# Rotary query tiles of the MLA branch: how the gain and rotary product is taken from PSUM, and how the turned rows reach their partitions

A Trainium2 kernel in raw Bass, reviewed for correctness before it was run.

## The reference

~~~python
import jax
import jax.numpy as jnp
from jax import lax
import numpy as np
D_MODEL = 1024
BATCH = 1
SEQ = 512
DEPTH = 2
N_META = 16
BLOCK = 128
EPS = 1e-6
FOX_HEADS = 8
FOX_HEAD_DIM = 64
MLA_HEADS = 8
MLA_Q_RANK = 256
MLA_KV_RANK = 128
MLA_NOPE_DIM = 64
MLA_ROPE_DIM = 32
MLA_V_DIM = 64
ROPE_THETA = 10000.0
SWA_Q_HEADS = 8
SWA_KV_HEADS = 2
SWA_HEAD_DIM = 64
WINDOW = 128
N_BRANCH = 3
BRANCH_WIDTH = FOX_HEADS * FOX_HEAD_DIM
D_FF = 2816
CONV_WIDTH = 3
IN_SPLITS = (FOX_HEADS * FOX_HEAD_DIM, FOX_HEADS * FOX_HEAD_DIM, FOX_HEADS * FOX_HEAD_DIM, FOX_HEADS,
             MLA_Q_RANK, MLA_KV_RANK, MLA_ROPE_DIM,
             SWA_Q_HEADS * SWA_HEAD_DIM, SWA_KV_HEADS * SWA_HEAD_DIM, SWA_KV_HEADS * SWA_HEAD_DIM,
             N_BRANCH * D_MODEL)
IN_WIDTH = sum(IN_SPLITS)
kernel_name = 'hybrid_fox_mla_swa_convffn'
def rms_norm(x, g):
    xf = x.astype(jnp.float32)
    y = xf * lax.rsqrt(jnp.mean(xf * xf, axis=-1, keepdims=True) + EPS)
    return (y * g.astype(jnp.float32)).astype(x.dtype)
def rope(x, pos):
    half = x.shape[-1] // 2
    freqs = ROPE_THETA ** (-jnp.arange(half, dtype=jnp.float32) / half)
    ang = pos.astype(jnp.float32)[:, None] * freqs[None, :]
    cos = jnp.cos(ang)[:, None, :]
    sin = jnp.sin(ang)[:, None, :]
    xf = x.astype(jnp.float32)
    x1, x2 = xf[..., :half], xf[..., half:]
    return jnp.concatenate([x1 * cos - x2 * sin, x2 * cos + x1 * sin], axis=-1).astype(x.dtype)
def alibi_slopes(n_heads):
    return jnp.exp2(-8.0 * jnp.arange(1, n_heads + 1, dtype=jnp.float32) / n_heads)
def causal_block_attention(q, k, v, log_decay=None):
    B, L, H, dk = q.shape
    M = N_META
    nb = (L - M) // BLOCK
    scale = dk ** -0.5
    pos = jnp.arange(L)
    def attend(qb, qpos, kk, vv, kpos, qdec=None, kdec=None):
        s = jnp.einsum('bqhd,bkhd->bhqk', qb, kk, preferred_element_type=jnp.float32) * scale
        if qdec is not None:
            s = s + jnp.swapaxes(qdec, 1, 2)[..., :, None] - jnp.swapaxes(kdec, 1, 2)[..., None, :]
        s = jnp.where(kpos[None, :] <= qpos[:, None], s, -jnp.inf)
        p = jax.nn.softmax(s, axis=-1).astype(vv.dtype)
        return jnp.einsum('bhqk,bkhd->bqhd', p, vv)
    qb = q[:, M:].reshape(B, nb, BLOCK, H, dk).swapaxes(0, 1)
    posb = pos[M:].reshape(nb, BLOCK)
    if log_decay is not None:
        meta = attend(q[:, :M], pos[:M], k[:, :M], v[:, :M], pos[:M], log_decay[:, :M], log_decay[:, :M])
        decb = log_decay[:, M:].reshape(B, nb, BLOCK, H).swapaxes(0, 1)
        real = lax.map(lambda a: attend(a[0], a[1], k, v, pos, a[2], log_decay), (qb, posb, decb))
    else:
        meta = attend(q[:, :M], pos[:M], k[:, :M], v[:, :M], pos[:M])
        real = lax.map(lambda a: attend(a[0], a[1], k, v, pos), (qb, posb))
    real = real.swapaxes(0, 1).reshape(B, L - M, H, v.shape[-1])
    return jnp.concatenate([meta, real], axis=1)
def sliding_window_attention(q, k, v, sinks, slopes):
    B, L, Hq, d = q.shape
    Hkv = k.shape[2]
    G = Hq // Hkv
    M = N_META
    nb = (L - M) // BLOCK
    scale = d ** -0.5
    q = q.reshape(B, L, Hkv, G, d)
    sinks = sinks.astype(jnp.float32).reshape(Hkv, G)
    slopes = slopes.reshape(Hkv, G, 1, 1)
    def attend(qq, kk, vv, valid, dist):
        s = jnp.einsum('...qhgd,...khd->...hgqk', qq, kk, preferred_element_type=jnp.float32) * scale - slopes * dist
        s = jnp.where(valid, s, -jnp.inf)
        sink = jnp.broadcast_to(sinks[:, :, None, None], s.shape[:-1] + (1,))
        p = jax.nn.softmax(jnp.concatenate([s, sink], axis=-1), axis=-1)[..., :-1].astype(vv.dtype)
        return jnp.einsum('...hgqk,...khd->...qhgd', p, vv)
    mpos = jnp.arange(M)
    mdist = (mpos[:, None] - mpos[None, :]).astype(jnp.float32)
    meta = attend(q[:, :M], k[:, :M], v[:, :M], mdist >= 0, mdist)
    def band(t):
        tr = t[:, M:].reshape(B, nb, BLOCK, Hkv, d)
        prev = jnp.concatenate([jnp.zeros_like(tr[:, :1]), tr[:, :-1]], axis=1)
        meta_t = jnp.broadcast_to(t[:, None, :M], (B, nb, M, Hkv, d))
        return jnp.concatenate([meta_t, prev, tr], axis=2)
    blk = jnp.arange(nb)
    qpos = M + blk[:, None] * BLOCK + jnp.arange(BLOCK)[None, :]
    band_pos = M + (blk[:, None] - 1) * BLOCK + jnp.arange(2 * BLOCK)[None, :]
    band_dist = qpos[:, :, None] - band_pos[:, None, :]
    band_ok = (band_pos[:, None, :] >= M) & (band_dist >= 0) & (band_dist < WINDOW)
    meta_dist = qpos[:, :, None] - mpos[None, None, :]
    valid = jnp.concatenate([jnp.ones((nb, BLOCK, M), dtype=bool), band_ok], axis=-1)
    dist = jnp.concatenate([meta_dist, band_dist], axis=-1).astype(jnp.float32)
    qr = q[:, M:].reshape(B, nb, BLOCK, Hkv, G, d)
    real = attend(qr, band(k), band(v), valid[:, None, None], dist[:, None, None])
    return jnp.concatenate([meta.reshape(B, M, Hq, d), real.reshape(B, L - M, Hq, d)], axis=1)
def mixer_block(h, norm1_g, w_in, fox_forget_b, fox_q_g, fox_k_g, mla_q_a_g, mla_w_q_up, mla_kv_a_g,
                mla_w_kv_up, mla_q_g, mla_k_g, swa_q_g, swa_k_g, swa_sinks, w_branch, w_o):
    B, L, _ = h.shape
    pos = jnp.arange(L)
    xn = rms_norm(h, norm1_g)
    proj = xn @ w_in
    offsets = [int(o) for o in np.cumsum(IN_SPLITS)[:-1]]
    fq, fk, fv, ff, cq, ckv, krope, sq, sk, sv, gates = jnp.split(proj, offsets, axis=-1)
    fq = rms_norm(fq.reshape(B, L, FOX_HEADS, FOX_HEAD_DIM), fox_q_g)
    fk = rms_norm(fk.reshape(B, L, FOX_HEADS, FOX_HEAD_DIM), fox_k_g)
    fv = fv.reshape(B, L, FOX_HEADS, FOX_HEAD_DIM)
    log_decay = jnp.cumsum(jax.nn.log_sigmoid((ff + fox_forget_b).astype(jnp.float32)), axis=1)
    out_a = causal_block_attention(fq, fk, fv, log_decay)
    q = (rms_norm(cq, mla_q_a_g) @ mla_w_q_up).reshape(B, L, MLA_HEADS, MLA_NOPE_DIM + MLA_ROPE_DIM)
    q = rms_norm(q, mla_q_g)
    q = jnp.concatenate([q[..., :MLA_NOPE_DIM], rope(q[..., MLA_NOPE_DIM:], pos)], axis=-1)
    kv = (rms_norm(ckv, mla_kv_a_g) @ mla_w_kv_up).reshape(B, L, MLA_HEADS, MLA_NOPE_DIM + MLA_V_DIM)
    k_nope, v_mla = kv[..., :MLA_NOPE_DIM], kv[..., MLA_NOPE_DIM:]
    k = jnp.concatenate([k_nope, jnp.broadcast_to(krope[:, :, None, :], (B, L, MLA_HEADS, MLA_ROPE_DIM))], axis=-1)
    k = rms_norm(k, mla_k_g)
    k = jnp.concatenate([k[..., :MLA_NOPE_DIM], rope(k[..., MLA_NOPE_DIM:], pos)], axis=-1)
    out_b = causal_block_attention(q, k, v_mla)
    sq = rms_norm(sq.reshape(B, L, SWA_Q_HEADS, SWA_HEAD_DIM), swa_q_g)
    sk = rms_norm(sk.reshape(B, L, SWA_KV_HEADS, SWA_HEAD_DIM), swa_k_g)
    sv = sv.reshape(B, L, SWA_KV_HEADS, SWA_HEAD_DIM)
    out_c = sliding_window_attention(sq, sk, sv, swa_sinks, alibi_slopes(SWA_Q_HEADS))
    branches = jnp.stack([out_a.reshape(B, L, BRANCH_WIDTH), out_b.reshape(B, L, BRANCH_WIDTH),
                          out_c.reshape(B, L, BRANCH_WIDTH)], axis=2)
    g = jax.nn.sigmoid(gates.reshape(B, L, N_BRANCH, D_MODEL))
    y = jnp.einsum('blnc,ncd->blnd', branches, w_branch)
    merged = jnp.sum(g * y, axis=2)
    return h + merged @ w_o
def conv_ffn(h, norm2_g, w_up, conv_w, conv_b, w_down):
    L = h.shape[1]
    u = rms_norm(h, norm2_g) @ w_up
    up = jnp.pad(u, ((0, 0), (CONV_WIDTH - 1, 0), (0, 0)))
    c = conv_b
    for i in range(CONV_WIDTH):
        c = c + conv_w[i] * up[:, i:i + L]
    gate, val = jnp.split(c, 2, axis=-1)
    return h + (jax.nn.silu(gate) * val) @ w_down
def setup_inputs(seed: int = 0) -> dict:
    key = jax.random.key(seed)
    ks = jax.random.split(key, 23)
    f32 = jnp.float32
    nrm = lambda k, shape, s: jax.random.normal(k, shape, f32) * s
    gain = lambda k, shape: 1.0 + 0.1 * jax.random.normal(k, shape, f32)
    return {
        'x': nrm(ks[0], (BATCH, SEQ, D_MODEL), 1.0),
        'meta_tokens': nrm(ks[1], (N_META, D_MODEL), 1.0),
        'norm1_g': gain(ks[2], (DEPTH, D_MODEL)),
        'w_in': nrm(ks[3], (DEPTH, D_MODEL, IN_WIDTH), D_MODEL ** -0.5),
        'fox_forget_b': 3.0 + 0.1 * jax.random.normal(ks[4], (DEPTH, FOX_HEADS), f32),
        'fox_q_g': gain(ks[5], (DEPTH, FOX_HEAD_DIM)),
        'fox_k_g': gain(ks[6], (DEPTH, FOX_HEAD_DIM)),
        'mla_q_a_g': gain(ks[7], (DEPTH, MLA_Q_RANK)),
        'mla_w_q_up': nrm(ks[8], (DEPTH, MLA_Q_RANK, MLA_HEADS * (MLA_NOPE_DIM + MLA_ROPE_DIM)), MLA_Q_RANK ** -0.5),
        'mla_kv_a_g': gain(ks[9], (DEPTH, MLA_KV_RANK)),
        'mla_w_kv_up': nrm(ks[10], (DEPTH, MLA_KV_RANK, MLA_HEADS * (MLA_NOPE_DIM + MLA_V_DIM)), MLA_KV_RANK ** -0.5),
        'mla_q_g': gain(ks[11], (DEPTH, MLA_NOPE_DIM + MLA_ROPE_DIM)),
        'mla_k_g': gain(ks[12], (DEPTH, MLA_NOPE_DIM + MLA_ROPE_DIM)),
        'swa_q_g': gain(ks[13], (DEPTH, SWA_HEAD_DIM)),
        'swa_k_g': gain(ks[14], (DEPTH, SWA_HEAD_DIM)),
        'swa_sinks': nrm(ks[15], (DEPTH, SWA_Q_HEADS), 0.5),
        'w_branch': nrm(ks[16], (DEPTH, N_BRANCH, BRANCH_WIDTH, D_MODEL), BRANCH_WIDTH ** -0.5),
        'w_o': nrm(ks[17], (DEPTH, D_MODEL, D_MODEL), D_MODEL ** -0.5),
        'norm2_g': gain(ks[18], (DEPTH, D_MODEL)),
        'ffn_w_up': nrm(ks[19], (DEPTH, D_MODEL, 2 * D_FF), D_MODEL ** -0.5),
        'ffn_conv_w': nrm(ks[20], (DEPTH, CONV_WIDTH, 2 * D_FF), CONV_WIDTH ** -0.5),
        'ffn_conv_b': nrm(ks[21], (DEPTH, 2 * D_FF), 0.02),
        'ffn_w_down': nrm(ks[22], (DEPTH, D_FF, D_MODEL), D_FF ** -0.5),
    }
def reference(x, meta_tokens, norm1_g, w_in, fox_forget_b, fox_q_g, fox_k_g, mla_q_a_g, mla_w_q_up,
              mla_kv_a_g, mla_w_kv_up, mla_q_g, mla_k_g, swa_q_g, swa_k_g, swa_sinks, w_branch, w_o,
              norm2_g, ffn_w_up, ffn_conv_w, ffn_conv_b, ffn_w_down):
    B = x.shape[0]
    meta = jnp.broadcast_to(meta_tokens[None].astype(x.dtype), (B, N_META, x.shape[-1]))
    h = jnp.concatenate([meta, x], axis=1)
    for l in range(DEPTH):
        h = mixer_block(h, norm1_g[l], w_in[l], fox_forget_b[l], fox_q_g[l], fox_k_g[l], mla_q_a_g[l],
                        mla_w_q_up[l], mla_kv_a_g[l], mla_w_kv_up[l], mla_q_g[l], mla_k_g[l], swa_q_g[l],
                        swa_k_g[l], swa_sinks[l], w_branch[l], w_o[l])
        h = conv_ffn(h, norm2_g[l], ffn_w_up[l], ffn_conv_w[l], ffn_conv_b[l], ffn_w_down[l])
    return h[:, N_META:]
_drawn_inputs = setup_inputs
def setup_inputs(seed=0):
    import zlib
    import numpy as np
    out = dict(_drawn_inputs(seed))
    spreads = {}
    factors = {'fox_forget_b': 31.056,
     'mla_q_a_g': 4.684,
     'mla_kv_a_g': 2.97,
     'mla_q_g': 4.521,
     'mla_k_g': 4.714,
     'swa_q_g': 2.956,
     'swa_k_g': 2.999,
     'swa_sinks': 26.602,
     'ffn_conv_b': 2.684,
     'fox_k_g': 3.095}
    for name, (base, spread) in spreads.items():
        noise = np.random.default_rng([zlib.crc32(name.encode()), seed]).standard_normal(out[name].shape)
        drawn = base * np.exp(spread * noise) if base else spread * noise
        out[name] = jnp.asarray(drawn.astype(out[name].dtype))
    for name, factor in factors.items():
        out[name] = (out[name] * factor).astype(out[name].dtype)
    return out
~~~

## The kernel before

This version passed the check below.

Parts that the change does not touch are left out, as marked.

~~~python
import concourse.bass as bass
import numpy as np
from concourse import mybir
F32 = mybir.dt.float32
F32R = mybir.dt.float32r
ALU = mybir.AluOpType
ACT = mybir.ActivationFunctionType
P = 128
D = 1024
DEPTH = 2
SEQ = 512
META = 16
T = META + SEQ
TH = T // 2
TK = T + 2
KD = D // P
HEADS = 8
HD = 64
ROPE = 32
MQ = HD + ROPE
D_FF = 2816
FT = D_FF // P
EPS = 1e-6
NEG = -1.0e30
BIG = 3.0e38
PAIRS = HEADS // 2
KT = SEQ // P
MAX_PLACE = (None, 0, 2, 1)
FOX, MLA, SWA = range(3)
JOBS = [(FOX, p) for p in range(PAIRS)] + [(SWA, p) for p in range(PAIRS)] + [(MLA, p) for p in range(PAIRS)]
FIRST_JOB = {FOX: 0, SWA: PAIRS, MLA: 2 * PAIRS}
SWA_PAIRS = (0, 2, 1, 3)
SWA_HEADS = [2 * p + e for p in SWA_PAIRS for e in range(2)]
BLK = 8
CW = BLK * P
RAW, SPLIT = 2, 3
AHEAD = 2
OT_RING = 6
G_RING = 4
PT_RING = 3
ZERO_FIRST = [0, 2, 4, 6]
ZERO_STEP = 2
OFF = np.cumsum([0, 512, 512, 512, 8, 256, 128, 32, 512, 128, 128])
O_FQ, O_FK, O_FV, O_FF, O_CQ, O_CKV, O_KR, O_SQ, O_SK, O_SV, O_GATE = (int(v) for v in OFF)
PC_N1, PC_N2 = 0, 8
PC_FQ, PC_FK, PC_QA, PC_KVA, PC_MQ, PC_MK, PC_SQ, PC_SK, PC_MKN = 16, 17, 18, 20, 21, 22, 23, 24, 25
GAINS = 26
PC_FB = 26
PC_SINK = 27
PC_SB = 35
PC_CW = 43
PC_CB = PC_CW + 3 * 2 * FT
PC_ALL = PC_CB + 2 * FT
WIDE = 528
SWM = META + 2 * P
CC_ID = 0
CC_ONE = CC_ID + P
CC_PAIR = CC_ONE + P
CC_GF = CC_PAIR + P
CC_ZERO = CC_GF + GAINS
CC_FIRST = CC_ZERO + 1
CC_WIDE = CC_FIRST
CC_SWM = CC_WIDE + WIDE
CC_BAND = CC_SWM + SWM
CC_TRI = CC_BAND + 1
CC_T0 = CC_BAND + 2 * P
ENDS_K, ENDS_Q, TAIL = META + 1, META + 2, 32
CC_ENDS = CC_T0 + SEQ
CC_ALL = CC_ENDS + 2 * 2 * ENDS_Q
FILL_W = 66
CC_CS = CC_ALL
CC_STORED = CC_CS + T
MEAN_OF = {"fq": HD, "fk": HD, "sq": HD, "sk": HD, "cq": 2 * P, "ckv": P, "mq": MQ, "mk": MQ}
NORMED = ("fq", "fk", "sq", "sk", "cq", "ckv", "mq", "mk")
BLOCKS = {"ff": KD, "fq": KD, "fk": KD, "fv": KD, "cq": KD, "ckv": KD, "sq": KD, "sk": KD, "sv": KD,
          "mq": 2, "mk": 1, "mv": 1, "g": KD, "y": PAIRS}
G_STORED_IN_H = {4: 0, 5: 1, 6: 4, 7: 5}
Y_LAST = [4, 5, 6, 7, 0, 1, 2, 3]
STAT_LAG = 2
NORM_LAG = 4
RS_LEAD = 14
BEGIN = [66, 100, 127, 158, 194, 224, 255, 284, 325, 355, 388, 424]
ORDER = 'gF0 fk0 fv0 fq1 gF2 fk1 fq2 fk2 fv1 fv2 fq3 gF1 fk3 sq0 fv3 gF3 sk sq1 sq2 sv gF6 yF1 gF4 sq3 gF5 yF0 cq0 cq1 gF7 yF2 yF4 ckv yF5 yF6 mq1 yF3 mv0 mq0 yF7 gS0 mk0 gS1 mv1 mq2 gS3 gS2 mq3 yS1 mk1 gS5 mq4 yS0 mv2 gS4 mq5 yS2 mk2 gS6 mq6 yS3 gS7 yS4 mq7 yS5 mk3 gM0 gM5 mv3 yS6 yS7 gM6 gM1 gM4 gM2 gM7 gM3'
M_LEAD = 25
M_STEP = 2.0
NT_LEAD = 4
ST_HEAD = 7
PV_LAG = 3
ST_END = 10
ZEROS = 4
ZERO_AT = 17
FIRST_STAT = 1
FIRST_LEAD = 15
FIRST_STEP = 0.7
START = [9, 18, 10, 24, 14, 22, 15]
LAG = {('dve', 'M'): 1, ('act', 'O'): -1, ('pool', 'high'): 1, ('act', 'head copy'): 1, ('dve', 'rope'): 3, ('dve', 'join'): 3, ('act', 'high'): 1, ('act', 'layer stat'): 2, ('pe', 'RS'): -1, ('pool', 'extras2'): -4, ('pool', 'zero low'): -3, ('pe', 'PVM'): -1, ('pe', 'PV'): -1, ('act', 'VE'): -1, ('act', 'RS'): -2, ('pe', 'layer stat'): 3, ('dve', 'rope2'): 3, ('act', 'rope'): -2, ('sp', 'extras'): -3, ('dve', 'MM'): 0, ('dve', 'decay'): -3, ('pool', 'head copy'): 1, ('act', 'PVM'): -2, ('pe', 'M'): 1, ('act', 'decay'): 2, ('dve', 'decay2'): 1, ('act', 'STM'): -1, ('act', 'ST'): -1, ('pool', 'ones'): -3, ('dve', 'turn'): 2, ('pe', 'NT'): 1, ('dve', 'recip'): -2, ('dve', 'heads'): -1, ('pool', 'zero values'): 1, ('dve', 'layer stat'): -2, ('act', 'tanh'): 2, ('pool', 'extras'): -4, ('pe', 'MM'): 1}
NUDGE = {}
LATE = {'sk': 3, 'cq': 8, 'fv': 1, 'fq': 1, 'mq': 1, 'mv': 0, 'fk': 0, 'mk': 2, 'sv': 1, 'ckv': 3, 'sq': 1}
# ... lines 99 to 145 left out
class Signal:
    def __init__(self, nc, name, counts):
        self.sem = nc.alloc_semaphore(name)
# ... lines 149 to 157 left out
class Tile:
    def __init__(self, kind, m, i):
# ... lines 160 to 164 left out
        self.n = None
        self.raw = None
def label(step):
    return " ".join(f"{x.kind}{x.m}" if isinstance(x, Tile) else str(x) for x in step if not isinstance(x, dict))
def mixer_plan():
# ... lines 170 to 202 left out
    for t in tiles:
        if t.kind in NORMED:
            t.raw = raws % 3
            raws += 2 if t.kind == "mq" else 1
    normed = 0
    for t in tiles:
        e = end[t.i]
        put(e, 0, "done", t)
        if t.kind in NORMED:
# ... lines 212 to 230 left out
            if t.kind == "mq":
                put(e + 1, 6, "turn", t)
            put(at + 2 + (START[-1] if t.m == 0 and t.kind == "fq" else 0), 7, "high", t)
            assert next_in_slot[t.i] >= e + STAT_LAG + 1, (t.kind, t.m, next_in_slot[t.i] - e)
# ... lines 235 to 294 left out
    for engine in ("pe", "dve", "act", "pool", "sp"):
# ... lines 296 to 298 left out
        plan[engine] = [x[3] for x in mine]
    turn, holder = 0, [None, None, None]
    for s in plan["pe"]:
        kind = s[0]
# ... lines 303 to 320 left out
        else:
            continue
        s[-1]["bank"] = turn
        if not holder[turn]:
            holder[turn] = ("stat_copied", ("n1",))
        if holder[turn]:
            s[-1]["before"].append(holder[turn])
        holder[turn] = takes
        turn = (turn + 1) % 3
    return plan
def weight_plan(order):
# ... lines 332 to 346 left out
PLAN = weight_plan(mixer_plan()["order"])
CHUNKS = DEPTH * len(PLAN) // BLK
assert len(PLAN) % BLK == 0
def build(nc, W, H, PRM, CST, POS, OUT, SCR, counts):
    plan = mixer_plan()
    tiles, order = plan["tiles"], plan["order"]
    LB = len(PLAN)
# ... lines 354 to 361 left out
    xl = sb("xl", [P, KD, T], F32R)
    raw = sb("raw", [P, RAW, CW])
    wh = [sb(f"wh{i}", [P, CW], F32R) for i in range(SPLIT)]
    wl = [sb(f"wl{i}", [P, CW], F32R) for i in range(SPLIT)]
# ... lines 366 to 389 left out
    krr = sb("krr", [P, T])
    gq = sb("gq", [P, T])
    gsb_at = at[0]
    gsb = sb("gsb", [P, G_RING, T])
# ... lines 394 to 400 left out
    at[0] = mixer_end
    rawt = sb("rawt", [P, 3, T])
    sq = sb("sq", [P, 2, T])
    ssum = sb("ssum", [P, T])
# ... lines 405 to 430 left out
    ps = [nc.alloc_psum_tensor(f"ps{i}", [P, 1024], F32) for i in range(4)]
# ... lines 432 to 437 left out
    CENTRE = 512 - TH
    SLOTS = (2, 3, 0, 1)
    DN_SLOTS = (2, 3, 0, 1, 0, 1, 2, 3)
    def full(slot):
        return ps[slot][:, CENTRE:CENTRE + T]
    def last_bank(m):
        return ps[SLOTS[m // 2]][:, m % 2 * 512:m % 2 * 512 + SEQ]
    def half(slot, j):
        return ps[slot][:, CENTRE + j * TH:CENTRE + (j + 1) * TH]
    signals = []
    def S(name):
        s = Signal(nc, name, counts)
        signals.append(s)
        return s
    s_first = nc.alloc_semaphore("first_constants_loaded")
    s_cst = nc.alloc_semaphore("constants_loaded")
    s_cs = nc.alloc_semaphore("turns_loaded")
    s_prm = nc.alloc_semaphore("params_loaded")
    s_hin = [nc.alloc_semaphore(f"input_loaded{i}") for i in range(KD // 2)]
    s_out = nc.alloc_semaphore("output_stored")
    s_raw = [nc.alloc_semaphore(f"chunk_loaded{i}") for i in range(RAW)]
    s_hi = nc.alloc_semaphore("chunk_high_part")
    s_lo = nc.alloc_semaphore("chunk_split")
    s_start = nc.alloc_semaphore("chunk_started")
    ready_made = S("small_tiles_ready")
    tile_ready = S("tile_ready")
    residual_updated = S("residual_updated")
    residual_squared = S("residual_squared")
    sum_ready = S("sum_squares_ready")
    high_ready = S("high_part_ready")
    low_ready = S("low_part_ready")
    copied = S("tile_copied")
    squared = S("tile_squared")
    squares_joined = S("latent_squares_joined")
    stat_ready = S("statistic_ready")
    guess_ready = S("rsqrt_guess_ready")
    stat_copied = S("statistic_copied")
    layer_scale = S("layer_scale_ready")
    values_scaled = S("values_scaled")
    raw_taken = S("tile_scaled_down")
    query_turned = S("query_turned")
    rope_copied = S("rope_key_copied")
    rope_scaled = S("rope_key_scaled")
    key_filled = S("key_filled")
    gate_taken = S("gate_copied")
    values_tail = S("values_tail_transposed")
    values_ended = S("values_tail_placed")
    stat_taken = S("statistic_taken")
    normed = S("tile_normed")
    logit_taken = S("decay_logit_taken")
    decay_logit = S("decay_logit")
    decay_log1p = S("decay_log1p")
    decay_ready = S("decay_rows_ready")
    rope_squared = S("rope_key_squared")
    rope_stat = S("rope_key_statistic_ready")
    rope_summed = S("rope_key_sum_copied")
    zeroed = S("key_rows_zeroed")
    patterned = S("constant_rows_pattern_rounded")
    filled = [S(f"constant_rows_filled{i}") for i in range(2)]
    low_zeroed = S("low_key_column_zeroed")
    shift_zeroed = S("shift_row_zeroed")
    query_high = S("query_high_part")
    query_low = S("query_low_part")
    key_high = S("key_high_part")
    key_low = S("key_low_part")
    extras_loaded = S("extra_rows_loaded")
    extras_placed = S("extra_rows_placed")
    query_doubled = S("query_doubled")
    key_doubled = S("key_doubled")
    latent_high = S("latent_high_part")
    latent_ready = S("latent_ready")
    values_copied = S("values_copied")
    values_transposed = S("values_transposed")
    values_placed = S("values_placed")
    scores_made = S("scores_for_max")
    max_taken = S("max_taken")
    shift_transposed = S("shift_transposed")
# ... lines 515 to 574 left out
    for t in tiles:
        if t.kind not in NORMED:
            continue
        places = [t.raw, (t.raw + 1) % 3] if t.kind == "mq" else [t.raw]
        raw_before[t.i] = [raws[i] for i in places if i in raws]
        for i in places:
# ... lines 581 to 606 left out
    ST_ITEMS = [(e, t) for e in range(2) for t in range(KT)]
# ... lines 608 to 643 left out
    with block as blk:
        @blk.sync
        def _(sp):
            def load(n):
                if n >= CHUNKS:
                    return
                if n >= RAW:
                    sp.wait_ge(s_lo, n - RAW + 1)
                sp.dma_start(raw[:, n % RAW, :], W[n, :, :]).then_inc(s_raw[n % RAW], 16)
            def advance(l, i):
                n = l * LB + i
# ... lines 655 to 726 left out
        def _(pool):
# ... lines 728 to 732 left out
            def chunk_low(c):
# ... lines 734 to 737 left out
                for a in range(0, CW, CW // 4):
                    part = slice(a, a + CW // 4)
                    ins = nc.gpsimd.tensor_tensor(wl[c % SPLIT][:, part], raw[:, c % RAW, part],
                                                  wh[c % SPLIT][:, part].bitcast(F32), ALU.subtract)
                ins.then_inc(s_lo, 1)
# ... lines 743 to 769 left out
            for l in range(DEPTH):
                n_blocks = 0
                for s in plan["pool"]:
# ... lines 773 to 775 left out
                    elif s[0] == "first zero":
                        if l == 0 and s[1] == 0:
                            for lo, hi, n, value in ((0, P, 0, 0), (HD, HD + 2, 0, 1), (32, 34, 1, 1), (MQ, MQ + 1, 2, 1), (0, 1, 3, 1)):
                                settled()
                                dst = pattern[lo:hi, :, :] if value == 0 else pattern[lo:hi, n, :]
                                src = unit[lo:hi, value:value + 1].broadcast_to([hi - lo, (1 if value else 4) * FILL_W])
                                if value == 0:
                                    dst = dst.rearrange("p a b -> p (a b)")
                                nc.gpsimd.tensor_copy(dst, src).then_inc(patterned.sem, patterned.tick((value, n)))
                                began["last"] = (patterned.sem, patterned.at(value, n))
                    elif s[0] == "zero values":
# ... lines 787 to 922 left out
        def _(act):
# ... lines 924 to 955 left out
            for l in range(DEPTH):
                for s in plan["act"]:
# ... lines 958 to 963 left out
                    elif s[0] == "done":
                        t = s[1]
                        if t.kind in NORMED:
# ... lines 967 to 969 left out
                            if t.kind == "mq":
                                nc.scalar.activation(sq[0:MQ, t.n % 2, :], full(t.slot)[0:MQ, :],
                                                     ACT.Square).then_inc(squared.sem, squared.tick((l, t.i)))
                            else:
                                for before in raw_before[t.i]:
                                    act.wait_ge(raw_taken.sem, raw_taken.at(l, before))
                                copy(rawt[:, t.raw, :], full(t.slot)).then_inc(copied.sem, copied.tick((l, t.i)))
                                nc.scalar.activation(sq[:, t.n % 2, :], full(t.slot),
                                                     ACT.Square).then_inc(squared.sem, squared.tick((l, t.i)))
                        elif t.kind == "ff":
                            act.wait_ge(tile_ready.sem, tile_ready.at(l, t.i))
# ... lines 981 to 1062 left out
                        elif t.kind == "cq":
                            for k in range(2):
                                act.wait_ge(raw_taken.sem, raw_taken.at(l, t.joint.i if k == 0 else t.i))
                                copy(lath[:, k, :], q32[:, k, :]).then_inc(
                                    latent_high.sem, latent_high.tick((l, "lat", k)))
                        elif t.kind == "ckv":
                            act.wait_ge(raw_taken.sem, raw_taken.at(l, t.i))
                            copy(lath[:, 2, :], q32[:, 0, :]).then_inc(
                                latent_high.sem, latent_high.tick((l, "lat", 2)))
                        elif t.kind == "mq":
                            e = t.m % 2
                            act.wait_ge(raw_taken.sem, raw_taken.at(l, t.i))
                            copy(xq[0:MQ, j % 2, e, :], here[0:MQ, :]).then_inc(
                                query_high.sem, query_high.tick((l, j, e)))
                        else:
                            for e in range(2):
                                act.wait_ge(raw_taken.sem, raw_taken.at(l, t.i if e == 1 else -t.i))
                                copy(xk[0:MQ, j % 2, e, 1:T + 1], q32[0:MQ, e, :]).then_inc(
                                    key_high.sem, key_high.tick((l, j, e)))
                    elif s[0] == "kfill":
                        j, e = s[1], s[2]
                        i, kv = j % 2, JOBS[j][1] % 2
                        src = slice(kv * HD, (kv + 1) * HD)
                        act.wait_ge(scores_ready.sem, scores_ready.at(l, j - 2, 1, KT - 1))
                        act.wait_ge(key_low.sem, key_low.at(l, "sk"))
                        own, other = slice(e * HD, (e + 1) * HD), slice((1 - e) * HD, (2 - e) * HD)
                        copy(xk[own, i, e, 1:T + 1], skh[src, :].bitcast(F32))
                        copy(yk[own, i, e, 1:T + 1], skh[src, :].bitcast(F32))
                        copy(yk[other, i, e, 1:T + 1], skl[src, :].bitcast(F32)).then_inc(
                            key_filled.sem, key_filled.tick((l, j)))
                    elif s[0] == "head copy":
                        j = s[1]
                        act.wait_ge(heads_ready.sem, heads_ready.at(l, j))
                        if j >= OT_RING:
                            act.wait_ge(tile_ready.sem, tile_ready.at(l, last_y[JOBS[j - OT_RING][0]]))
                        copy(oth[:, ot_at(j), :], oraw[:, 0:T]).then_inc(heads_high.sem, heads_high.tick((l, j)))
                    elif s[0] == "rope":
                        act.wait_ge(rope_scaled.sem, rope_scaled.at(l))
                        nc.scalar.activation(krr[ROPE:HD, :], krt[HD:MQ, :], ACT.Square).then_inc(
                            rope_squared.sem, rope_squared.tick((l,)))
                    elif s[0] == "RS":
                        j, place = s[1], s[2]
                        act.wait_ge(rope_stat.sem, rope_stat.at(l, j))
                        act.wait_ge(extras_placed.sem, extras_placed.at(l, PAIRS * 2 - 1))
                        copy(rope_sum[:, j * TH:(j + 1) * TH], banks[place["bank"]][:, 0:TH]).then_inc(
                            rope_summed.sem, rope_summed.tick((l, j)))
                    elif s[0] in ("VT", "VE"):
                        t, second, place = s[1], s[2], s[3]
                        n = value_sets.index(f"{t.kind}{t.m}") + second
                        last = s[0] == "VE"
                        ready = values_tail if last else values_transposed
                        act.wait_ge(ready.sem, ready.at(l, n))
                        act.wait_ge(zeroed.sem, zeroed.at(l, "values"))
                        if n >= 2:
                            j = last_job(n - 2)
                            act.wait_ge(product_done.sem, product_done.at(l, j, 1, KT - 1))
                        window = t.kind == "sv"
                        dst = vx[:, n % 2, :, :].rearrange("p t (c f) -> p t c f", f=HD)
                        src = banks[place["bank"]].rearrange("p (t c f) -> p t c f", c=2, f=HD)
                        for e in range(2):
                            c = second if window else e
                            if last:
                                ins = copy(dst[TAIL:TAIL + ENDS_K, KT, 2 * e, :], src[0:ENDS_K, 0, c, :])
                            else:
                                copy(dst[0:ENDS_K, KT, 2 * e, :], src[0:ENDS_K, 0, c, :])
                                ins = copy(dst[:, 0:KT, 2 * e, :], src[:, 0:KT, c, :])
                        if last:
                            ins.then_inc(values_ended.sem, values_ended.tick((l, t.kind, t.m, second)))
                        else:
                            ins.then_inc(values_placed.sem, values_placed.tick((l, t.kind, t.m, second)))
                    elif s[0] == "NT":
                        j, place = s[1], s[2]
                        br, p = JOBS[j]
# ... lines 1136 to 1144 left out
                    elif s[0] == "STM":
# ... lines 1146 to 1150 left out
                        bank = banks[s[2]["bank"]]
                        src = bank[0:ENDS_K, 0:2 * HD].rearrange("p (e c) -> p e c", c=HD)
                        if br == SWA:
                            for e in range(2):
                                c = PC_SB + 2 * p + e
                                nc.scalar.activation(ptm[0:ENDS_K, e, 0:ENDS_Q], src[:, e, 0:ENDS_Q], ACT.Exp,
                                                     bias=prm[0:ENDS_K, l, c:c + 1])
                        else:
                            nc.scalar.activation(ptm[0:ENDS_K, :, 0:ENDS_Q], src[:, :, 0:ENDS_Q], ACT.Exp)
                        ins = nc.scalar.activation(ptm[TAIL:TAIL + ENDS_K, :, ENDS_Q:2 * ENDS_Q],
                                                   src[:, :, ENDS_Q:2 * ENDS_Q], ACT.Exp)
                        ins.then_inc(meta_probs_ready.sem, meta_probs_ready.tick((l, j)))
                    elif s[0] == "ST":
# ... lines 1164 to 1242 left out
        def _(pe):
# ... lines 1244 to 1274 left out
            for l in range(DEPTH):
# ... lines 1276 to 1279 left out
                for s in plan["pe"]:
# ... lines 1281 to 1315 left out
                    elif s[0] == "stat":
                        t = s[1]
                        pe.wait_ge(squared.sem, squared.at(l, t.i))
                        if t.kind == "mq":
                            pe.wait_ge(query_turned.sem, query_turned.at(l, t.i))
                        if t.kind == "cq":
                            pe.wait_ge(squares_joined.sem, squares_joined.at(l))
# ... lines 1323 to 1550 left out
        def _(dve):
            def high_part(c):
# ... lines 1553 to 1555 left out
                if c >= SPLIT:
                    dve.wait_ge(s_start, c - SPLIT + 2)
                nc.vector.tensor_copy(wh[c % SPLIT][:, :], raw[:, c % RAW, :]).then_inc(s_hi, 1)
            def advance(l, i):
                n = l * LB + i
# ... lines 1561 to 1618 left out
            for k in range(KD):
                low_input(0, k)
                if k == 0:
                    high_part(0)
                    dve.wait_ge(s_hi, 1)
                    nc.vector.tensor_tensor(wl[0][:, :], raw[:, 0, :], wh[0][:, :].bitcast(F32), ALU.subtract).then_inc(
                        s_lo, 1)
                elif k == 3:
# ... lines 1627 to 1639 left out
            for l in range(DEPTH):
                n_blocks = 0
                for s in plan["dve"]:
# ... lines 1643 to 1652 left out
                    elif s[0] == "join":
                        t = s[1]
                        dve.wait_ge(squared.sem, squared.at(l, t.i))
                        nc.vector.tensor_tensor(sq[:, t.n % 2, :], sq[:, 0, :], sq[:, 1, :], ALU.add).then_inc(
                            squares_joined.sem, squares_joined.tick((l,)))
# ... lines 1658 to 1663 left out
                            nc.vector.tensor_tensor(ssum[:, :], full(t.slot), rope_sum, ALU.add).then_inc(
                                stat_taken.sem, stat_taken.tick((l, t.i)))
                        elif t.kind != "mq":
                            dve.wait_ge(stat_ready.sem, stat_ready.at(l, t.i))
                            if stat_before[t.i] is not None:
                                dve.wait_ge(raw_taken.sem, raw_taken.at(l, stat_before[t.i]))
                            nc.vector.scalar_tensor_tensor(
                                out=ssum[:, :], in0=teps[:, :], scalar=float(MEAN_OF[t.kind]), in1=full(t.slot),
                                op0=ALU.mult, op1=ALU.add).then_inc(stat_taken.sem, stat_taken.tick((l, t.i)))
                    elif s[0] == "done":
                        t = s[1]
                        src = full(t.slot)
                        if t.kind in ("fv", "sv"):
                            n = value_sets.index(f"{t.kind}{t.m}")
                            dve.wait_ge(tile_ready.sem, tile_ready.at(l, t.i))
                            if n > 0:
                                dve.wait_ge(values_tail.sem, values_tail.at(l, n - 1))
                            nc.vector.scalar_tensor_tensor(
                                out=vt[:, 1:T + 1], in0=src, scalar=-0.5 / D, in1=lrstd[:, :],
                                op0=ALU.mult, op1=ALU.mult).then_inc(
                                values_scaled.sem, values_scaled.tick((l, t.kind, t.m)))
                        elif t.kind == "g":
                            dve.wait_ge(tile_ready.sem, tile_ready.at(l, t.i))
                            if t.m[0] == MLA and t.m[1] in G_STORED_IN_H:
                                dve.wait_ge(scores_ready.sem, scores_ready.at(l, len(JOBS) - 2, 1, KT - 1))
                            elif t.m[0] != FOX:
                                before = gate_before(t.m)
                                if before is None:
                                    dve.wait_ge(key_filled.sem, key_filled.at(l, FIRST_JOB[SWA] + 1))
                                else:
                                    dve.wait_ge(gate_used.sem, gate_used.at(l, "sum", *before))
                            nc.vector.scalar_tensor_tensor(
                                out=gate_tile(t.m), in0=src, scalar=-0.5 / D, in1=lrstd[:, :],
                                op0=ALU.mult, op1=ALU.mult).then_inc(gate_taken.sem, gate_taken.tick((l,) + t.m))
                        elif t.kind == "mq":
                            dve.wait_ge(tile_ready.sem, tile_ready.at(l, t.i))
                            main, turned = rawt[:, t.raw, :], rawt[:, (t.raw + 1) % 3, :]
                            for before in raw_before[t.i]:
                                dve.wait_ge(raw_taken.sem, raw_taken.at(l, before))
                            nc.vector.tensor_tensor(turned[HD:MQ, :], src[MQ:P, :], gq[MQ:P, :], ALU.mult)
                            dve.wait_ge(squared.sem, squared.at(l, t.i))
                            nc.vector.tensor_tensor(main[0:MQ, :], src[0:MQ, :], gq[0:MQ, :], ALU.mult).then_inc(
                                query_turned.sem, query_turned.tick((l, t.i)))
                        elif t.kind == "y":
                            br, d = t.m
                            gate = gate_tile(t.m)
                            dve.wait_ge(tile_ready.sem, tile_ready.at(l, t.i))
                            dve.wait_ge(gate_ready.sem, gate_ready.at(l, br, d))
                            nc.vector.scalar_tensor_tensor(out=gate, in0=gate, scalar=1.0, in1=src, op0=ALU.add,
                                                           op1=ALU.mult).then_inc(
                                gate_used.sem, gate_used.tick((l, br, d)))
                            dve.wait_ge(gate_used.sem, gate_used.at(l, br, d))
                            if br != FOX:
                                nc.vector.tensor_tensor(merged[:, d, :], merged[:, d, :], gate, ALU.add).then_inc(
                                    gate_used.sem, gate_used.tick((l, "sum", br, d)))
                                dve.wait_ge(gate_used.sem, gate_used.at(l, "sum", br, d))
                            if br == MLA and d != Y_LAST[0]:
                                low_of_merged(l, Y_LAST[Y_LAST.index(d) - 1])
                    elif s[0] == "decay":
                        fz, raw_logit, fm = osum[0:HEADS, 0:T], oraw[0:HEADS, 0:T], osum[32:32 + HEADS, 0:T]
                        dve.wait_ge(logit_taken.sem, logit_taken.at(l))
                        nc.vector.scalar_tensor_tensor(out=fz, in0=raw_logit, scalar=-0.5 / D, in1=lrstd[0:HEADS, :],
                                                       op0=ALU.mult, op1=ALU.mult).then_inc(
                            decay_logit.sem, decay_logit.tick((l,)))
                        dve.wait_ge(decay_logit.sem, decay_logit.at(l))
                        step(nc.vector.tensor_scalar(fm, fz, prm[0:HEADS, l, PC_FB:PC_FB + 1], 0.0, ALU.add, ALU.min),
                             l, "decay", 4)
                    elif s[0] == "decay2":
                        if l == 0:
                            dve.wait_ge(s_cst, 32)
                        dve.wait_ge(s_cs, 16 * (l + 1))
                        fm, fl = osum[32:32 + HEADS, 0:T], oraw[32:32 + HEADS, 0:T]
                        fs, nld = oraw[0:HEADS, 0:T], osum[0:HEADS, 0:T]
                        dve.wait_ge(decay_log1p.sem, decay_log1p.at(l))
                        step(nc.vector.tensor_tensor(fs, fl, fm, ALU.subtract), l, "decay", 0)
                        step(nc.vector.tensor_tensor_scan(nld, cs[0:HEADS, :], fs, 0.0, ALU.mult, ALU.add),
                             l, "decay", 1)
                        step(nc.vector.tensor_copy(nd[0:HEADS, 0, :], nld), l, "decay", 3)
                        nc.vector.tensor_tensor(nd[0:HEADS, 1, :], nld, nd[0:HEADS, 0, :].bitcast(F32),
                                                ALU.subtract).then_inc(decay_ready.sem, decay_ready.tick((l,)))
                    elif s[0] == "turn":
                        t = s[1]
                        main, turned = rawt[:, t.raw, :], rawt[:, (t.raw + 1) % 3, :]
                        dve.wait_ge(query_turned.sem, query_turned.at(l, t.i))
                        nc.vector.tensor_tensor(main[HD:MQ, :], main[HD:MQ, :], turned[HD:MQ, :], ALU.add).then_inc(
                            dve_step.sem, dve_step.tick((l, "turned", t.m)))
                    elif s[0] == "newton":
                        t = s[1]
                        newton(l, t.i, MEAN_OF[t.kind], has_eps=t.kind not in ("mq", "mk"))
                        low_parts_taken(l, t)
                    elif s[0] == "norm":
                        t, part = s[1], s[2]
                        here = q32[:, t.n % 2, :]
                        src = rawt[:, t.raw, :]
                        done = t.i
                        if t.kind in ("fq", "sq", "fk", "sk"):
                            col = {"fq": PC_FQ, "sq": PC_SQ, "fk": PC_FK, "sk": PC_SK}[t.kind]
                            ins = nc.vector.scalar_tensor_tensor(out=here, in0=src, scalar=gain[:, l, col:col + 1],
                                                                 in1=rstd[:, :], op0=ALU.mult, op1=ALU.mult)
                        elif t.kind == "cq":
                            done = t.joint.i if part == 0 else t.i
                            a = t.joint.raw if part == 0 else t.raw
                            ins = nc.vector.scalar_tensor_tensor(
                                out=q32[:, part, :], in0=rawt[:, a, :],
                                scalar=gain[:, l, PC_QA + part:PC_QA + part + 1],
                                in1=rstd[:, :], op0=ALU.mult, op1=ALU.mult)
                        elif t.kind == "ckv":
                            ins = nc.vector.scalar_tensor_tensor(
                                out=q32[:, 0, :], in0=src, scalar=gain[:, l, PC_KVA:PC_KVA + 1],
                                in1=rstd[:, :], op0=ALU.mult, op1=ALU.mult)
                        elif t.kind == "mq":
                            dve.wait_ge(dve_step.sem, dve_step.at(l, "turned", t.m))
                            ins = nc.vector.tensor_tensor(here[0:MQ, :], src[0:MQ, :], rstd[0:MQ, :], ALU.mult)
                        else:
                            e = part
                            own, turned = slice(e * HD, (e + 1) * HD), slice(e * HD, e * HD + ROPE)
                            nc.vector.scalar_tensor_tensor(
                                out=q32[0:HD, e, :], in0=src[own, :], scalar=gain[own, l, PC_MKN:PC_MKN + 1],
                                in1=rstd[own, :], op0=ALU.mult, op1=ALU.mult)
                            ins = nc.vector.tensor_tensor(q32[HD:MQ, e, :], krr[turned, :], rstd[turned, :], ALU.mult)
                            done = t.i if e == 1 else -t.i
                        ins.then_inc(raw_taken.sem, raw_taken.tick((l, done)))
                    elif s[0] == "rope":
                        gk, first = gsb[:, 2, :], gsb[:, 3, :]
                        dve.wait_ge(rope_copied.sem, rope_copied.at(l))
                        nc.vector.scalar_tensor_tensor(out=krt[HD:P, :], in0=krt[HD:P, :], scalar=-0.5 / D,
                                                       in1=lrstd[HD:P, :], op0=ALU.mult, op1=ALU.mult).then_inc(
                            rope_scaled.sem, rope_scaled.tick((l,)))
                        nc.vector.tensor_scalar(gq[:, :], cs, gain[:, l, PC_MQ:PC_MQ + 1], None, ALU.mult)
                        step(nc.vector.tensor_scalar(gk, cs, gain[:, l, PC_MK:PC_MK + 1], None, ALU.mult),
                             l, "rope", 0)
# ... lines 1795 to 1901 left out
                for f in range(FT):
                    for side, dst in ((0, cg), (1, cv)):
# ... lines 1904 to 1906 left out
                        if t == 0:
                            newton(l, "n2", D)
                        src = full(SLOTS[t % 4])
                        dst = dst[:, f % 2, :]
                        cw = PC_CW + 3 * m
                        dve.wait_ge(tile_ready.sem, tile_ready.at(l, "up", t))
                        nc.vector.tensor_tensor(src[:, skip:T], src[:, skip:T], rstd[:, skip:T], ALU.mult).then_inc(
                            up_scaled.sem, up_scaled.tick((l, t)))
                        dve.wait_ge(conv_scaled.sem, conv_scaled.at(l, t))
                        step(nc.vector.scalar_tensor_tensor(
                            out=dst[:, skip + 1:T], in0=src[:, skip:T - 1], scalar=prm[:, l, cw + 1:cw + 2],
                            in1=dst[:, skip + 1:T], op0=ALU.mult, op1=ALU.add), l, "conv", t)
                        nc.vector.scalar_tensor_tensor(
                            out=dst[:, skip + 2:T], in0=src[:, skip:T - 2], scalar=prm[:, l, cw:cw + 1],
                            in1=dst[:, skip + 2:T], op0=ALU.mult, op1=ALU.add).then_inc(
                            up_freed.sem, up_freed.tick((l, t)))
# ... lines 1923 to 1942 left out
def pack_weights(inp):
# ... lines 1944 to 1986 left out
    W = np.zeros((CHUNKS, P, CW), np.float32)
# ... lines 1988 to 2019 left out
def kernel(**inputs):
# ... lines 2021 to 2031 left out
    def program(counts):
        nc = bacc.Bacc("TRN2", target_bir_lowering=False, num_devices=1, dynamic_dma_scratch_size=2048)
        args = [nc.dram_tensor(n, a.shape, F32, kind="ExternalInput").ap() for n, a in arrays.items()]
        args.append(nc.dram_tensor("out", (P, KD, SEQ), F32, kind="ExternalOutput").ap())
        args.append(nc.dram_tensor("residual", (P, KD, T), F32, kind="Internal").ap())
# ... lines 2037 to 2044 left out
~~~

## The change

The vector engine used to take each `mq` tile out of PSUM with two multiplies, one for the 32 turned rows and one for the 96 main rows. The change does it in a single 128-partition multiply by `gq` into `rawt[:, t.raw, :]`. The scalar engine then moves rows `MQ:P` down to `HD:MQ` of the neighbouring `rawt` place, under a new signal `rows_shifted`. The vector engine's later `turn` add waits on that signal, so one multiply and one wait leave the busy vector queue.

~~~diff
--- before.py
+++ after.py
@@ -474,9 +474,10 @@
     stat_copied = S("statistic_copied")
     layer_scale = S("layer_scale_ready")
     values_scaled = S("values_scaled")
     raw_taken = S("tile_scaled_down")
-    query_turned = S("query_turned")
+    query_turned = S("query_multiplied")
+    rows_shifted = S("query_turned_rows_shifted")
     rope_copied = S("rope_key_copied")
     rope_scaled = S("rope_key_scaled")
     key_filled = S("key_filled")
     gate_taken = S("gate_copied")
@@ -1095,8 +1096,13 @@
                         act.wait_ge(heads_ready.sem, heads_ready.at(l, j))
                         if j >= OT_RING:
                             act.wait_ge(tile_ready.sem, tile_ready.at(l, last_y[JOBS[j - OT_RING][0]]))
                         copy(oth[:, ot_at(j), :], oraw[:, 0:T]).then_inc(heads_high.sem, heads_high.tick((l, j)))
+                    elif s[0] == "turn":
+                        t = s[1]
+                        act.wait_ge(query_turned.sem, query_turned.at(l, t.i))
+                        copy(rawt[HD:MQ, (t.raw + 1) % 3, :], rawt[MQ:P, t.raw, :]).then_inc(
+                            rows_shifted.sem, rows_shifted.tick((l, t.i)))
                     elif s[0] == "rope":
                         act.wait_ge(rope_scaled.sem, rope_scaled.at(l))
                         nc.scalar.activation(krr[ROPE:HD, :], krt[HD:MQ, :], ACT.Square).then_inc(
                             rope_squared.sem, rope_squared.tick((l,)))
@@ -1696,14 +1702,11 @@
                                 out=gate_tile(t.m), in0=src, scalar=-0.5 / D, in1=lrstd[:, :],
                                 op0=ALU.mult, op1=ALU.mult).then_inc(gate_taken.sem, gate_taken.tick((l,) + t.m))
                         elif t.kind == "mq":
                             dve.wait_ge(tile_ready.sem, tile_ready.at(l, t.i))
-                            main, turned = rawt[:, t.raw, :], rawt[:, (t.raw + 1) % 3, :]
                             for before in raw_before[t.i]:
                                 dve.wait_ge(raw_taken.sem, raw_taken.at(l, before))
-                            nc.vector.tensor_tensor(turned[HD:MQ, :], src[MQ:P, :], gq[MQ:P, :], ALU.mult)
-                            dve.wait_ge(squared.sem, squared.at(l, t.i))
-                            nc.vector.tensor_tensor(main[0:MQ, :], src[0:MQ, :], gq[0:MQ, :], ALU.mult).then_inc(
+                            nc.vector.tensor_tensor(rawt[:, t.raw, :], src, gq[:, :], ALU.mult).then_inc(
                                 query_turned.sem, query_turned.tick((l, t.i)))
                         elif t.kind == "y":
                             br, d = t.m
                             gate = gate_tile(t.m)
@@ -1743,9 +1746,9 @@
                                                 ALU.subtract).then_inc(decay_ready.sem, decay_ready.tick((l,)))
                     elif s[0] == "turn":
                         t = s[1]
                         main, turned = rawt[:, t.raw, :], rawt[:, (t.raw + 1) % 3, :]
-                        dve.wait_ge(query_turned.sem, query_turned.at(l, t.i))
+                        dve.wait_ge(rows_shifted.sem, rows_shifted.at(l, t.i))
                         nc.vector.tensor_tensor(main[HD:MQ, :], main[HD:MQ, :], turned[HD:MQ, :], ALU.add).then_inc(
                             dve_step.sem, dve_step.tick((l, "turned", t.m)))
                     elif s[0] == "newton":
                         t = s[1]
~~~

## The check

The check is the build for the chip, then a run in the instruction-level simulator with its race detector on. The run must end, and the outputs must be finite and agree with the reference within bounds. The ways it can end:

A. it passes
B. a data race: two accesses to the same memory (SBUF, PSUM or DRAM) that nothing orders, a PSUM bank conflict among them
C. a semaphore race: a wait that different increments can meet, or an increment or clear that is not ordered with a wait and can change what the wait sees
D. deadlock or hang: instructions wait on each other for ever, whether the build finds the cycle, the simulator stops, or the run times out
E. NaN or inf turns up in an output or on the way
F. wrong values: finite, but they differ from the reference by more than the check allows
G. a read of memory that was never written or still holds another tile's data, or an access out of bounds
H. the build refuses the kernel: no space, an operand or instruction that the hardware rules do not allow, or a check of the builder such as low-precision accumulation
I. the chip stops the program with an error

## The review, before the run

**PSUM slot of an `mq` tile (least trusted).** PE writes `full(t.slot)` and ticks `tile_ready`. Two engines then read it.
- The scalar engine runs `nc.scalar.activation(sq[0:MQ, t.n % 2, :], full(t.slot)[0:MQ, :], ACT.Square)` over partitions 0–95.
- The vector engine now runs `nc.vector.tensor_tensor(rawt[:, t.raw, :], src, gq[:, :], ALU.mult)` over partitions 0–127.

`full` covers columns 248–775 of a 1024-column fp32 tensor, so both engines read both banks of the slot, in quadrants 0, 1 and 2.

The old code kept these reads apart. The multiply of `src[MQ:P, :]` touched only quadrant 3 and could overlap the Square. Then `dve.wait_ge(squared.sem, squared.at(l, t.i))` held back the multiply of `src[0:MQ, :]`. That wait protected no SBUF bytes: Square writes `sq` and the multiply writes `rawt`. Its visible purpose is to order the two PSUM reads, and the change deletes it.

Looking for another order:
- The vector engine's remaining waits are `tile_ready` and `raw_taken` of earlier tiles. `raw_taken` is its own signal and says nothing about this tile's Square.
- The hidden lines ahead of the Square cannot wait for this tile's `query_turned`. In the old kernel that tick came after `squared`, so such a wait would have deadlocked.
- PE's `stat` waits for both `squared` and `query_turned`. That protects the slot from being overwritten, but does not order the two readers.

Both engines are therefore released by the same `tile_ready`. Each streams 528 columns, roughly half a microsecond or more, so they overlap. The Trainium skill's PSUM page says that two engines in one bank and quadrant collide even when both only read. This happens on 8 tiles in each of 2 layers. The one doubt is whether the detector counts read against read; the care taken in the old code suggests that it does.

**`rawt`, place `raw`.** The multiply now also writes rows 96–127. Earlier users are covered by the `raw_before` waits. ACT reads those rows after `query_turned`. A later user waits for this tile's `raw_taken`, which follows `norm`, the `turned` step, `rows_shifted` and so the ACT copy. Safe.

**`rawt`, place `raw + 1`.** The writer is now ACT. It waits for `query_turned`, which the vector engine ticks after waiting on `raw_taken` for both places. The add reads it after `rows_shifted`. Safe.

**The add itself.** `main[HD:MQ]` was written by the multiply. `rows_shifted` implies `query_turned` through ACT, so replacing the wait loses nothing.

**Signal counts.** Per layer there are 8 ticks and 8 uses of `rows_shifted`, keyed `(l, t.i)`. `query_turned` still ticks once per tile and is waited on by PE and ACT. `tick` and `at` use the same keys.

**Schedule and deadlock.** The lags are per engine, and kinds such as `rope` are already handled on two engines, so `put(e + 1, 6, "turn", t)` should reach ACT too. ACT's turn sits at `e + 1`, and the vector engine's at `e + 3` by `('dve', 'turn'): 2`. ACT steps pulled early by up to 2 wait on PE steps up to about `e + 2`. PE's `stat` needs `squared` and `query_turned`, which both come from `e`. No cycle found, though part of the plan is hidden.

**Shapes and operand rules.** The ACT copy moves 32 partitions from start 96 to start 64, both quadrant starts. The multiply has one PSUM and one SBUF input, both starting at partition 0. `gq` is written on all 128 rows in `rope`, and the old code already read all of them. No unwritten bytes are read.

**Numerics.** The same fp32 products are formed, the copy is fp32, and the add is unchanged.

Chances: A 0.17, B 0.74, C 0.01, D 0.04, E 0.005, F 0.015, G 0.005, H 0.01, I 0.005.

Forecast: B

## The result

The version failed with a data race.

~~~text
PsumBankConflict: PSUM bank conflict (core 0): Activation READ(ps0) and the earlier DVE READ(ps0) both use PSUM bank 0, partitions 0-31, and nothing orders them: the earlier instruction is DVE instruction #426 and engine Activation is only synchronized with DVE instructions through #425. Two engines may not access one 2048-byte PSUM bank within the same 32-partition quadrant at the same time, reads included and whether or not their bytes overlap (here partitions 0-127 on DVE and 0-95 on Activation): the bank is one single-ported RAM per partition and the hardware does not arbitrate. On trn2 the NEFF runs to completion and NRT reports TRAINIUM_NC_ERROR_TYPE_PSUM_COLLISION (NRT_EXEC_COMPLETED_WITH_ERR, code 1004), a colliding read can return corrupted data and a colliding Activation or DVE write is mostly dropped; measured for every pairing of a PE write, an Activation read or write and a DVE read or write in one block, clean across quadrants and across banks. Order the two with a semaphore wait, or put them on different banks. (neuron-cc's scheduler fences such pairs, in a pass concourse does not run; Tile serializes the accesses to each PSUM bank.)
Prior Instruction I-22974 : DVE TensorTensor wait:S[tile_scaled_down]>=15 out=[dt.float32@rawt_82_set+528:[[1584, 128], [1, 528]]] in=[dt.float32@ps0_set+248:[[1024, 128], [1, 528]], dt.float32@gq_76_set:[[528, 128], [1, 528]]] op=AluOpType.mult  update:S[query_multiplied]++1
Current Instruction I-3795 : ACT Activation wait:S[statistic_ready]>=15 out=[dt.float32@sq_83_set:[[1056, 96], [1, 528]]] in=[dt.float32@ps0_set+248:[[1024, 96], [1, 528]], 0, 1, 0] func=ActivationFunctionType.Square  update:S[tile_squared]++1
~~~

## The repair

A later version passed the same check. Against the failing version:

~~~diff
--- before.py
+++ after.py
@@ -1699,18 +1699,19 @@
                                 else:
                                     dve.wait_ge(gate_used.sem, gate_used.at(l, "sum", *before))
                             nc.vector.scalar_tensor_tensor(
                                 out=gate_tile(t.m), in0=src, scalar=-0.5 / D, in1=lrstd[:, :],
                                 op0=ALU.mult, op1=ALU.mult).then_inc(gate_taken.sem, gate_taken.tick((l,) + t.m))
                         elif t.kind == "mq":
                             dve.wait_ge(tile_ready.sem, tile_ready.at(l, t.i))
                             for before in raw_before[t.i]:
                                 dve.wait_ge(raw_taken.sem, raw_taken.at(l, before))
+                            dve.wait_ge(squared.sem, squared.at(l, t.i))
                             nc.vector.tensor_tensor(rawt[:, t.raw, :], src, gq[:, :], ALU.mult).then_inc(
                                 query_turned.sem, query_turned.tick((l, t.i)))
                         elif t.kind == "y":
                             br, d = t.m
                             gate = gate_tile(t.m)
                             dve.wait_ge(tile_ready.sem, tile_ready.at(l, t.i))
                             dve.wait_ge(gate_ready.sem, gate_ready.at(l, br, d))
                             nc.vector.scalar_tensor_tensor(out=gate, in0=gate, scalar=1.0, in1=src, op0=ALU.add,
                                                            op1=ALU.mult).then_inc(
~~~

## Why

**The fault.** Each `mq` tile leaves PSUM through two readers. The scalar engine squares it with `nc.scalar.activation(sq[0:MQ, t.n % 2, :], full(t.slot)[0:MQ, :],`, which covers partitions 0–95. The vector engine multiplies it by `gq`.

Before the change the vector engine did this in two instructions. The first read `src[MQ:P, :]`, which is partitions 96–127 only, a quadrant that the Square never touches. Then came `dve.wait_ge(squared.sem, squared.at(l, t.i))`, and only then the read of `src[0:MQ, :]`. In these instructions the two engines shared no quadrant without a wait between them.

The change joined the two multiplies into `nc.vector.tensor_tensor(rawt[:, t.raw, :], src, gq[:, :], ALU.mult)` over all 128 partitions and deleted the wait. Between these two instructions nothing in SBUF needed that wait, since Square writes `sq` and the multiply writes `rawt`. What it ordered was the two reads of the PSUM slot.

**The message.** `full(slot)` starts at column `CENTRE`, which is 512 − 264 = 248, and runs 528 columns, as `ps0_set+248` with count 528 shows. A bank holds 512 fp32 columns, so each reader takes columns 248–511 of the first bank and 512–775 of the second. On partitions they share quadrants 0, 1 and 2. The detector names one of these places, bank 0 with partitions 0–31.

The vector read was the earlier of the two. Its printed wait is `S[tile_scaled_down]>=15`, which is `raw_taken` and concerns earlier tiles. The Square's printed wait is `S[statistic_ready]>=15`. The scalar engine is synchronized with the vector engine "through #425", and the multiply is #426, the very next vector instruction. No wait in either direction covers the pair. The tool counts two reads as a conflict because the bank is single-ported.

**The repair.** It adds one line, `dve.wait_ge(squared.sem, squared.at(l, t.i))`, before the joined multiply. The Square carries the increment of `squared` itself, so the vector read starts only after the Square has finished. This cures the conflict, because the two accesses are now ordered on the machine. The same lines serve every `mq` tile in both layers.

The wait closes no cycle through `query_turned`. In the old kernel that signal was already ticked after the same wait, so the lines ahead of the Square could not depend on it there, and the change does not touch them. The change's new scalar `turn` step does wait on `query_turned`, but it is planned by `put(e + 1, 6, "turn", t)`, one step after the tile's `done`. The passing run agrees.

One cost follows from the code: the rows 96–127, which the old code could multiply beside the Square, now wait for it too.

**Unconnected lines.** The repair leaves the rename to `"query_multiplied"`, the new signal `rows_shifted`, the scalar `turn` copy and the vector wait on `rows_shifted` as they were. That version passed, so none of them is the cause.

**Not settled.** The run stopped at its first conflict, so it does not show how many other `mq` tiles were unordered. Which tile and which layer this one was is not counted out. The report shows missing order; it does not show that the two reads overlapped in time.

## On a chip

Yes, if the two reads meet in time: the Trainium skill's PSUM page reports, measured on trn2, that a ScalarE read and a VectorE read of one bank and quadrant raise `PSUM_COLLISION` (status 1004, with the run going to its end) and that colliding readers mostly get wrong data. Here that could spoil the squares, the product, or both; whether the two overlap in this schedule on a chip is not shown.

## The review in hindsight

The forecast and the place were right. The deciding step was to ask what the deleted `squared` wait had protected: "That wait protected no SBUF bytes", hence the two PSUM reads. It then compared partitions (96–127 apart from 0–95 before, 0–127 against 0–95 after) and searched for another order through `raw_taken` and `query_turned`.

Two statements went further than the evidence. "Both engines are therefore released by the same `tile_ready`" and "so they overlap" were taken for granted. The tool prints a `statistic_ready` wait on the Square and lists the vector read as the earlier one, so their starts need not coincide. The argument did not need overlap; the lack of any order was enough. Likewise "This happens on 8 tiles in each of 2 layers" holds for the text of the lines, while the run shows one pair.

The one doubt the review named, whether the detector counts read against read, was a fair one: the PSUM page it cited answers that for the chip, and the detector's rule was open until the run.

## What to carry to other kernels

When a change deletes a wait, ask what it ordered besides bytes written: two engines that only read one PSUM bank in the same 32-partition quadrant still need an order. When two instructions are joined into one over more partitions, list again the quadrants and banks it touches and which other engines use them. Check whether a wait that stood before only one of the old instructions is now needed before the joined one.
